# A change to a kernel

A Trainium2 kernel in Tile. Each change is traced through the code before it is run; then its result is given, and at the end why.

## The inputs

From the reference program:

~~~python
D_MODEL = 1024
BATCH = 1
SEQ = 256
DEPTH = 2
CTX_LEN = 256
GRID_W = 64
EPS = 1e-6
N_MOD = 6
A_HEADS = 8
A_DIM = 64
A_QBLOCK = 128
ROPE_THETA = 10000.0
B_HEADS = 8
B_DIM = 128
B_CHUNK = 64
SHORT_CONV = 5
C_WIDTH = 1024
C_BLOCKS = 16
LRU_C = 8.0
N_BRANCH = 3
P_HEADS = 8
P_KEYS = 128
P_EXPERTS = P_KEYS * P_KEYS
P_QDIM = 256
P_TOPK = 16
P_BLOCK = 128
A_QKV = 3 * A_HEADS * 2 * A_DIM
B_QKV = 3 * B_HEADS * B_DIM
IN_SPLITS = (A_QKV, B_QKV, B_HEADS * B_DIM, 2 * B_HEADS, 2 * B_HEADS, C_WIDTH, C_WIDTH, N_BRANCH * D_MODEL)
IN_WIDTH = A_QKV + B_QKV + B_HEADS * B_DIM + 4 * B_HEADS + 2 * C_WIDTH + N_BRANCH * D_MODEL
kernel_name = "hybrid_diffattn_gdn_rglru_peer_prefix_dit"
~~~

The reference program's inputs, by name, type and shape:

~~~text
x: float32 [1, 256, 1024]
c: float32 [1, 1024]
ctx: float32 [1, 256, 1024]
c_ctx: float32 [1024]
w_ada: float32 [2, 1024, 6144]
b_ada: float32 [2, 6144]
norm1_g: float32 [2, 1024]
norm2_g: float32 [2, 1024]
w_in: float32 [2, 1024, 12320]
attn_qn_g: float32 [2, 64]
attn_kn_g: float32 [2, 64]
lam_q1: float32 [2, 64]
lam_k1: float32 [2, 64]
lam_q2: float32 [2, 64]
lam_k2: float32 [2, 64]
attn_sub_g: float32 [2, 128]
gdn_conv_w: float32 [2, 5, 3072]
gdn_a_log: float32 [2, 2, 8]
gdn_dt_bias: float32 [2, 2, 8]
gdn_norm_g: float32 [2, 128]
lru_conv_w: float32 [2, 5, 1024]
lru_conv_b: float32 [2, 1024]
lru_w_r: float32 [2, 2, 16, 64, 64]
lru_b_r: float32 [2, 2, 1024]
lru_w_i: float32 [2, 2, 16, 64, 64]
lru_b_i: float32 [2, 2, 1024]
lru_lambda: float32 [2, 2, 1024]
w_branch: float32 [2, 3, 1024, 1024]
w_out: float32 [2, 1024, 1024]
peer_wq: float32 [2, 1024, 2048]
peer_subkeys: float32 [2, 8, 2, 128, 128]
peer_u: float32 [2, 16384, 1024]
peer_v: float32 [2, 16384, 1024]
~~~

## The kernel

This version passes the check below. Parts that the changes do not touch are left out, as marked.

~~~python
import math
from contextlib import ExitStack
import numpy as np
import concourse.bass as bass
from concourse import mybir
F32 = mybir.dt.float32
F32R = mybir.dt.float32r
BF16 = mybir.dt.bfloat16
I32 = mybir.dt.int32
U32 = mybir.dt.uint32
AF = mybir.ActivationFunctionType
ALU = mybir.AluOpType
AX = mybir.AxisListType
PSUM = bass.MemoryType.PSUM
P = 128
NTOK = 512
NC = 256
DEPTH = 2
EPS = 1e-6
CST = {}
_o = 0
for _n, _w in (("ident", 128), ("inclT0", 128), ("inclT1", 128), ("off64", 128), ("prot", 128), ("sel1", 16),
# ... lines 23 to 25 left out
CSTW = _o
B_AQ, B_AK, B_AV, B_BQ, B_BK, B_BV, B_Z, B_CX, B_CG, B_MG = 0, 8, 16, 24, 32, 40, 48, 56, 64, 72
class Net:
    def __init__(self, tc, ctx, I, out, dbg=None, stop=None):
        self.tc, self.nc, self.ctx, self.I, self.out = tc, tc.nc, ctx, I, out
# ... lines 31 to 35 left out
        pool = lambda name, **kw: ctx.enter_context(tc.tile_pool(name=name, **kw))
# ... lines 37 to 42 left out
    def nm(self, s):
        self.uid += 1
        return f"{s}_{self.uid}"
    def t(self, pool, shape, dt=F32, tag=None, bufs=1):
        return pool.tile(shape, dt, name=self.nm(tag), tag=tag, bufs=bufs)
    def mm(self):
        return self.t(self.pp, [P, 512], F32, "mm", 2)
    def acc(self):
        self.nacc += 1
        return self.t(self.pp, [P, 512], F32, "ac" + (self.th or "gx"[self.nacc % 2]), 1)
    def px(self):
        return self.t(self.pp, [P, 512], F32, "p" + (self.th or "x"), 2)
    def pg(self):
        return self.t(self.pp, [P, 512], F32, "pg", 2)
    th, nacc = None, 0
    def dbgout(self, name, ap):
        if name in self.dbg:
            self.nc.sync.dma_start(self.dbg[name], ap)
    def split(self, h, l, src, pool=False):
        self.S.copy(h, src)
        if pool:
            self.nc.gpsimd.tensor_tensor(l, src, h.bitcast(F32), ALU.subtract)
        else:
            self.V.tensor_tensor(l, src, h.bitcast(F32), ALU.subtract)
    def mm3(self, out, lh, ll, rh, rl, first, last):
        mm = self.T.matmul
        mm(out, lh, rh, start=first, stop=False)
        mm(out, lh, rl, start=False, stop=False)
        mm(out, ll, rh, start=False, stop=last)
    def rsqrt(self, pool, x, tag, n=3):
        V = self.V
        shp = list(x.shape)
        y = self.t(pool, shp, F32, tag + "y", 2)
        s = self.t(pool, shp, F32, tag + "s", 2)
        V.tensor_scalar(y.bitcast(I32), x.bitcast(I32), 1, None, ALU.arith_shift_right)
        V.tensor_scalar(y.bitcast(I32), y.bitcast(I32), -1.0, float(0x5F3759DF), ALU.mult, ALU.add)
        for _ in range(n):
            V.tensor_tensor(s, y, y, ALU.mult)
            V.scalar_tensor_tensor(s, s, -0.5, x, ALU.mult, ALU.mult)
            V.scalar_tensor_tensor(y, s, 1.5, y, ALU.add, ALU.mult)
        return y
    def wblock(self, dram):
        raw = self.t(self.wp, [P, 1024], F32, "wraw", 3)
        self.nc.sync.dma_start(raw, dram)
        wh = self.t(self.wp, [P, 1024], F32R, "wh", 2)
        wl = self.t(self.wp, [P, 1024], F32R, "wl", 2)
        self.wsum += self.wshare
        onp = self.wsum >= 1.0
        self.wsum -= 1.0 if onp else 0.0
        self.split(wh, wl, raw, onp)
        return wh, wl
    def tblock(self, ps, dram, t0, hl=None):
        hh, hlo = hl or (self.hh, self.hl)
        wh, wl = self.wblock(dram)
        for k in range(8):
            s = slice(k * P, (k + 1) * P)
            self.mm3(ps, wh[:, s], wl[:, s], hh[:, k, t0:], hlo[:, k, t0:], k == 0, k == 7)
    def consts(self):
        nc, V, cp = self.nc, self.V, self.cp
        c = cp.tile([P, CSTW], F32, name="cst")
        nc.sync.dma_start(c, self.I["cst"])
        self.C = {k: c[:, a:b] for k, (a, b) in CST.items()}
        self.identR = cp.tile([P, P], F32R, name="identR")
        V.tensor_copy(self.identR, self.C["ident"])
        self.selR = cp.tile([P, 32], F32R, name="selR")
        V.tensor_copy(self.selR, c[:, CST["sel1"][0]:CST["selh"][1]])
        self.onesR = cp.tile([P, P], F32R, name="onesR")
        ones = cp.tile([P, P], F32, name="ones")
        V.memset(ones, 1.0)
        self.ones = ones
        V.tensor_copy(self.onesR, ones)
        self.sel8 = cp.tile([8, 512], F32R, name="sel8R")
        with self.tc.tile_pool(name="s8p", bufs=1) as p:
            s8 = p.tile([8, 512], F32, name="s8")
            nc.sync.dma_start(s8, self.I["sel8"])
            V.tensor_copy(self.sel8, s8)
        self.mods = cp.tile([P, 2, 48, 2], F32, name="mods")
        self.q8 = cp.tile([P, 8], F32, name="q8")
        nc.sync.dma_start(self.q8, self.I["q8"])
    def ada_setup(self):
        nc, V, S = self.nc, self.V, self.S
        self.cs = self.cp.tile([P, 8, 2], F32, name="csil")
        nc.sync.dma_start(self.cs, self.I["cond"])
        self.bada = self.cp.tile([P, 2, 48], F32, name="bada")
        nc.sync.dma_start(self.bada, self.I["bada"].rearrange("l p m -> p l m"))
        th = self.cp.tile([P, 8, 2], F32, name="csth")
        S.activation(th, self.cs, AF.Tanh, scale=0.5)
        V.tensor_scalar(th, th, 0.5, 0.5, ALU.mult, ALU.add)
        V.tensor_tensor(self.cs, self.cs, th, ALU.mult)
    def ada(self, l, b):
        T = self.T
        ps = self.mm()
        for k in range(4):
            w = self.t(self.wp, [P, 2, 512], F32, "wraw", 3)
            self.nc.sync.dma_start(w, self.I["wada"][l, b, k])
            for i in range(2):
                T.matmul(ps[:2], self.cs[:, 2 * k + i], w[:, i], start=k + i == 0, stop=k + i == 4)
        row = self.t(self.wp, [2, 512], F32, "wl", 2)
        self.S.copy(row, ps[:2])
        pt = self.mm()[:, :8].rearrange("p (m c) -> p m c", c=2)
        for m in range(4):
            T.transpose(pt[:, m], row[:, m * P:(m + 1) * P], self.C["ident"][:2, :2])
        m = slice(4 * b, 4 * b + 4)
        self.V.tensor_tensor(self.mods[:, l, m], pt, self.bada[:, l, m].unsqueeze(2).to_broadcast([P, 4, 2]), ALU.add)
    def norm_sums(self, pool, x, t0, ks):
        self.r = lambda shape=None, dt=F32: self.t(pool, shape or [P, NTOK], dt, "hr", 8)
        if ks[0] == 0:
            self.nss = self.acc()
        for k in ks:
            self.ssq(x[:, k, t0:], self.nss[:8, :NTOK - t0], self.selR[:, 7:15], k == 0, k == 7)
    def hmod(self, pool, x, gname, l, mshift, mscale, t0):
        V, S = self.V, self.S
        g = self.t(pool, [P, 8], F32, "hg")
        self.nc.sync.dma_start(g, self.I[gname][l])
        A = self.t(pool, [P, 8, 2], F32, "hA")
        s0 = t0 // NC
        V.scalar_tensor_tensor(A[:, :, s0:], self.mods[:, l, 8 * mscale:8 * mscale + 8, s0:], 1.0,
                               g[:, :, None].to_broadcast([P, 8, 2 - s0]), ALU.add, ALU.mult)
        n = NTOK - t0
        rs = self.rowb(0, self.rows_rsqrt(self.nss[:8, :n], n, 1.0 / 1024, EPS), 0, n)
        self.hh = self.t(self.hp, [P, 8, NTOK], F32R, "hh")
        self.hl = self.t(self.hp, [P, 8, NTOK], F32R, "hl")
        for k in range(8):
            h = self.r([P, n])
            V.tensor_tensor(h, x[:, k, t0:], rs, ALU.mult)
            for sgi in range(s0, 2):
                a, b = sgi * NC - t0, (sgi + 1) * NC - t0
                S.activation(h[:, a:b], h[:, a:b], AF.Identity, scale=A[:, k, sgi:sgi + 1],
                             bias=self.mods[:, l, 8 * mshift + k, sgi:sgi + 1])
            self.split(self.hh[:, k, t0:], self.hl[:, k, t0:], h)
    def mixer(self, l, need):
        nc, V, S, T, I = self.nc, self.V, self.S, self.T, self.I
        self.l, self.need = l, need
        self.T0 = 0 if need else NC
        self.mgd = self.tc.dram_tile([P, 24, NTOK], F32, name=self.nm("mg"))
        self.ysd = [self.tc.dram_tile([P, 8, NTOK], F32, name=self.nm(f"ys{k}")) for k in range(3)]
        with ExitStack() as es:
            pool = lambda name: es.enter_context(self.tc.tile_pool(name=self.nm(name), bufs=1))
            mp, ring = pool("mx"), pool("ring")
            self.r = lambda shape=None, dt=F32: self.t(ring, shape or [P, NTOK], dt, "t" + self.th, self.RING[self.th])
            self.rg = lambda: self.t(ring, [P, 4, P], F32, "rg", 5)
            self.th = "g"
            self.mix_params(mp, l)
            self.gdn_gates(mp, l)
            gp, ap = pool("gdn"), pool("att")
            gs = [lambda j=j: self.merge_gate(ring, l, j) for j in range(24)]
            ad = [lambda b=b: self.ada(l, b) for b in range(4, 12)]
            if need:
                ad += [lambda b=b: self.ada(l + 1, b) for b in range(4)]
            g = self.chain(*(self.gdn_group(gp, l, i) for i in range(4)))
            x = self.chain(*(u for h in range(8) for u in (self.lru_chunk(l, h), self.att_head(ap, l, h))))
            f = self.chain(*(self.calls(us[i:i + 1]) for i in range(24) for us in (gs, ad)))
            self.weave(g, x, f, (24 + len(ad)) / 36)
            self.th = None
    RING = {"g": 6, "x": 8}
    RATE = {"in": (0.7, 0.07), "inv": (7, 5), "lev": (1, 0.25), "scan": (0.45, 0.12), "fin": (0.7, 0)}
    @staticmethod
    def chain(*gens):
        for g in gens:
            yield from g
    @staticmethod
    def calls(fs):
        for f in fs:
            f()
            yield
    def weave(self, g, x, f, fs):
        due = [0.0, 0.0]
        for kind in self.units(g, "g"):
            for i, (t, k) in enumerate(((x, 1.0), (f, fs))):
                due[i] += k * self.RATE[kind][i]
                n = int(due[i])
                due[i] -= n
                for _ in zip(range(n), self.units(t, "x")):
                    pass
        for _ in self.units(self.chain(f, x), "x"):
            pass
    def units(self, gen, th):
        while True:
            self.th = th
            u = next(gen, self)
            if u is self:
                return
            yield u
    def merge_gate(self, pool, l, j):
        T0, N = self.T0, NTOK - self.T0
        ps = self.mm()
        self.tblock(ps[:, :N], self.I["win"][l, B_MG + j], T0)
        th = self.t(pool, [P, N], F32, "mth", 1)
        self.S.activation(th, ps[:, :N], AF.Tanh, scale=0.5)
        self.nc.sync.dma_start(self.mgd[:, j, T0:], th)
    def mix_params(self, mp, l):
        nc, V, S, I = self.nc, self.V, self.S, self.I
        ld = lambda name, shape: self._ld(mp, name, shape, l)
        self.qkg = ld("qkg", [P, 2])
        self.subg = ld("subg", [P, 1])
        self.gcw = ld("gcw", [P, 24, 5])
        self.galog = ld("galog", [96, 2])
        self.gng = ld("gng", [P, 1])
        self.lcw = ld("lcw", [P, 8, 5])
        self.lcb = ld("lcb", [P, 8])
        self.lb = ld("lb", [P, 8, 4])
        self.llam = ld("llam", [P, 8, 2])
        lam_init = 0.8 - 0.6 * math.exp(-0.3 * l)
        V.tensor_scalar(self.subg, self.subg, 1.0 - lam_init, None, ALU.mult)
        V.tensor_scalar(self.gng, self.gng, 0.5, None, ALU.mult)
        V.tensor_scalar(self.lb, self.lb, 0.5, None, ALU.mult)
        lam4 = mp.tile([P, 4, 64], F32, name=self.nm("lam4"), tag="lam4")
        nc.sync.dma_start(lam4, I["lam4"][l].partition_broadcast(P))
        e = mp.tile([P, 2], F32, name=self.nm("lame"), tag="lame")
        for i in range(2):
            V.tensor_tensor_reduce(lam4[:, 2 * i], lam4[:, 2 * i], lam4[:, 2 * i + 1], 1.0, 0.0, ALU.mult, ALU.add, e[:, i:i + 1])
        S.activation(e, e, AF.Exp)
        self.nlam = mp.tile([P, 1], F32, name=self.nm("nlam"), tag="nlam")
        V.tensor_tensor(self.nlam, e[:, 1:2], e[:, 0:1], ALU.subtract)
        V.tensor_scalar(self.nlam, self.nlam, -lam_init, None, ALU.add)
        x = mp.tile([P, 8, 2], F32, name=self.nm("spx"), tag="spx")
        V.tensor_scalar(x, self.llam, -1.0, None, ALU.mult)
        sp = self.softplus(mp, x, "lsp")
        self.ch = mp.tile([P, 8, 2], F32, name=self.nm("ch"), tag="ch")
        V.tensor_scalar(self.ch, sp, -4.0, None, ALU.mult)
        self.nch = mp.tile([P, 8, 2], F32, name=self.nm("nch"), tag="nch")
        V.tensor_scalar(self.nch, sp, 4.0, None, ALU.mult)
    def _ld(self, mp, name, shape, l):
        t = mp.tile(shape, F32, name=self.nm(name), tag=name)
        self.nc.sync.dma_start(t, self.I[name][l])
        return t
    def softplus(self, pool, x, tag):
        V, S = self.V, self.S
        shp = list(x.shape)
        mk = lambda s: self.t(pool, shp, F32, tag + s)
        e, z, z2, p = mk("e"), mk("z"), mk("w"), mk("p")
        S.activation(e, x, AF.Abs)
        S.activation(e, e, AF.Exp, scale=-1.0)
        V.tensor_scalar(z, e, 2.0, None, ALU.add)
        V.reciprocal(z, z)
# ... lines 278 to 286 left out
    def gdn_gates(self, mp, l):
        nc, V, S, T, I = self.nc, self.V, self.S, self.T, self.I
        mk = lambda shape, tag, dt=F32: self.t(mp, shape, dt, tag)
        raw = self.t(self.wp, [P, 8, 96], F32, "wraw", 3)
        nc.sync.dma_start(raw, I["wba"][l])
        wh, wl = self.t(self.wp, [P, 8, 96], F32R, "wh", 2), self.t(self.wp, [P, 8, 96], F32R, "wl", 2)
        self.split(wh, wl, raw)
        ps = self.mm()
        for k in range(8):
            self.mm3(ps[:96], wh[:, k], wl[:, k], self.hh[:, k], self.hl[:, k], k == 0, k == 7)
        with self.tc.tile_pool(name=self.nm("gg"), bufs=1) as gp:
            bT = self.t(gp, [16, NTOK], F32, "bT")
            S.activation(bT, ps[:16], AF.Tanh, scale=0.5)
            V.tensor_scalar(bT, bT, 0.5, 0.5, ALU.mult, ALU.add)
            x = self.t(gp, [96, NTOK], F32, "gx")
            V.tensor_scalar(x, ps[:96], self.galog[:, 1:2], None, ALU.add)
            na = mk([96, 1], "na")
            S.activation(na, self.galog[:, 0:1], AF.Exp)
            V.tensor_scalar(na, na, -1.0, None, ALU.mult)
            sp = self.softplus(gp, x, "gsp")
            V.tensor_scalar(sp, sp, na, None, ALU.mult)
            G = self.t(gp, [96, 4, P], F32, "gG")
            D = self.t(gp, [96, 4, P], F32, "gD")
# ... lines 310 to 319 left out
            self.Gn, self.edl, self.bN, self.nbe = mk([P, 4, 16], "Gn"), mk([P, 4, 16], "edl"), mk([P, 4, 16], "bN"), mk([P, 4, 16], "nbe")
            self.nbN, self.nGn = mk([P, 4, 16], "nbN"), mk([P, 4, 16], "nGn")
            eg = self.t(gp, [P, 4, 16], F32, "eg")
            idt = self.C["ident"]
            for src, n, dst in ((G, 96, self.Gn), (D, 96, self.edl), (bT.rearrange("p (a b) -> p a b", a=4), 16, self.bN)):
                pt = self.px().rearrange("p (a b) -> p a b", a=4)
                for c in range(4):
                    T.transpose(pt[:, c, :n], src[:, c], idt[:n, :n])
                if n == 16:
                    S.copy(dst, pt[:, :, :n])
                else:
                    S.copy(dst[:, :, 0:8], pt[:, :, 32:40])
                    S.copy(dst[:, :, 8:16], pt[:, :, 64:72])
            V.tensor_scalar(self.nbN, self.bN, -1.0, None, ALU.mult)
            V.tensor_scalar(self.nGn, self.Gn, -1.0, None, ALU.mult)
            S.activation(self.edl, self.edl, AF.Exp)
            S.activation(eg, self.Gn, AF.Exp)
            for d in range(2):
                ed = eg[:, :, 8 * d:8 * d + 8]
                if d == 0:
                    V.scalar_tensor_tensor(self.nbe[:, :, 0:8], ed, -1.0, self.bN[:, :, 0:8], ALU.mult, ALU.mult)
                else:
                    V.tensor_scalar(self.nbe[:, :, 8:16], ed, -1.0, None, ALU.mult)
    def conv(self, ps, w, n, seg0, out, bias=None):
        V = self.V
        ns = 2 - seg0
        xs = self.r([P, n])
        self.S.copy(xs, ps[:, :n])
        x, o = (ap.rearrange("p (s t) -> p s t", s=ns) for ap in (xs, out))
        if bias is None:
            V.tensor_scalar(o, x, w[:, 2:3], None, ALU.mult)
        else:
            V.tensor_scalar(o, x, w[:, 2:3], bias, ALU.mult, ALU.add)
        for j in (0, 1, 3, 4):
            a, b = max(0, 2 - j), min(NC, NC + 2 - j)
            V.scalar_tensor_tensor(o[:, :, a:b], x[:, :, a + j - 2:b + j - 2], w[:, j:j + 1], o[:, :, a:b], ALU.mult, ALU.add)
    def ssq(self, x, ps, sel, first, last):
        n = x.shape[-1]
        sq, qh, ql = self.r([P, n]), self.r([P, n], F32R), self.r([P, n], F32R)
        self.S.activation(sq, x, AF.Square)
        self.split(qh, ql, sq)
        self.T.matmul(ps, sel, qh, start=first, stop=False)
        self.T.matmul(ps, sel, ql, start=False, stop=last)
    def rows_rsqrt(self, ps, n, scale, eps, post=None):
        V, S, T = self.V, self.S, self.T
        idt = self.C["ident"]
        c = n // P
        x8 = self.r([8, n])
        S.copy(x8, ps)
        pt = self.px().rearrange("p (a b) -> p a b", a=4)
        for k in range(c):
            T.transpose(pt[:, k, :8], x8[:, k * P:(k + 1) * P], idt[:8, :8])
        x = self.t(self.sp, [P, 4, 8], F32, "rqx", 2)[:, :c]
        V.tensor_scalar(x, pt[:, :c, :8], scale, eps, ALU.mult, ALU.add)
        y = self.rsqrt(self.sp, x, "rq")
        if post is not None:
            V.tensor_tensor(y, y, post[:, None, :].to_broadcast([P, c, 8]), ALU.mult)
        pb = self.px()
        for k in range(c):
            T.transpose(pb[:8, k * P:(k + 1) * P], y[:, k], idt)
        h, lo = self.r([8, n], F32R), self.r([8, n], F32R)
        self.split(h, lo, pb[:8, :n])
        return h, lo
    def rowb(self, row, hl, lo, hi):
        b = self.px()
        h, lw = hl
        n = h.shape[0]
        lhs = self.identR[:n, row:row + 1].to_broadcast([n, P])
        self.T.matmul(b[:, :hi - lo], lhs, h[:, lo:hi], start=True, stop=False)
        self.T.matmul(b[:, :hi - lo], lhs, lw[:, lo:hi], start=False, stop=True)
        return b[:, :hi - lo]
    def gdn_group(self, gp, l, g):
        nc, V, S, T, I = self.nc, self.V, self.S, self.T, self.I
        mk = lambda shape, tag, dt=F32, bufs=1: self.t(gp, shape, dt, tag, bufs)
        idt = self.C["ident"]
        T0 = self.T0
        c0 = T0 // P
        N = NTOK - T0
        v4 = lambda ap: ap.rearrange("p (a b) -> p a b", b=P)
        qT, kT = mk([P, 2, NTOK], "qT"), mk([P, 2, NTOK], "kT")
        kN, vN = mk([P, 2, 4, P], "kN"), mk([P, 2, 4, P], "vN")
        ss = self.acc()
        for hh in range(2):
            h = 2 * g + hh
            for w in (1, 0, 2):
                t0 = T0 if w == 0 else 0
                n = NTOK - t0
                ps = self.mm()
                self.tblock(ps[:, :n], I["win"][l, (B_BQ, B_BK, B_BV)[w] + h], t0)
                cv, th = self.r([P, n]), self.r([P, n])
                self.conv(ps, self.gcw[:, 8 * w + h], n, t0 // NC, cv)
                S.activation(th, cv, AF.Tanh, scale=0.5)
                if w == 2:
                    vT = self.r()
                    V.scalar_tensor_tensor(vT, th, 1.0, cv, ALU.add, ALU.mult)
                    pt = self.px()
                    for c in range(4):
                        T.transpose(pt[:, c * P:(c + 1) * P], vT[:, c * P:(c + 1) * P], idt)
                    S.activation(vN[:, hh].rearrange("p a b -> p (a b)"), pt, AF.Copy, scale=0.5)
                else:
                    dst = (qT, kT)[w][:, hh, t0:]
                    V.scalar_tensor_tensor(dst, th, 1.0, cv, ALU.add, ALU.mult)
                    row = 2 * hh + w
                    self.ssq(dst, ss[:8, t0:], self.selR[:, 7 - row:15 - row], hh == 0 and w == 1, hh == 1 and w == 0)
                yield "in"
        rs = self.rows_rsqrt(ss[:8], NTOK, 1.0, 4 * EPS, self.q8)
        for hh in range(2):
            for w in range(2):
                t0 = T0 if w == 0 else 0
                dst = (qT, kT)[w][:, hh, t0:]
                V.tensor_tensor(dst, dst, self.rowb(2 * hh + w, rs, t0, NTOK), ALU.mult)
            pt = self.px()
            for c in range(4):
                T.transpose(pt[:, c * P:(c + 1) * P], kT[:, hh, c * P:(c + 1) * P], idt)
            S.copy(kN[:, hh].rearrange("p a b -> p (a b)"), pt)
            yield "in"
        W, X = mk([P, 16, P], "W"), mk([P, 16, P], "X")
        QK, qg = mk([P, 4, 4, P], "QK"), mk([P, 4, 4, P], "qg")
        egl = mk([P, 4, 4], "egl", F32, 2)
        for hh in range(2):
            h = 2 * g + hh
            Ws = []
            for d in range(2):
                hd = 2 * hh + d
                hc = slice(8 * d + h, 8 * d + h + 1)
                gr = v4(self.rowb(32 + 32 * d + h, (self.Gh, self.Gl), 0, NTOK))
                E, EG = self.rg(), self.rg()
                e0 = c0 if d == 0 else 0
                for c in range(e0, 4):
                    V.tensor_scalar(E[:, c], gr[:, c], self.Gn[:, c, hc], 0.0, ALU.subtract, ALU.min)
                Ew = E
                if d == 0:
                    Ew = self.rg()
                    for c in range(4):
                        S.activation(Ew[:, c], gr[:, c], AF.Relu, bias=self.nGn[:, c, hc])
                    S.activation(Ew, Ew, AF.Exp, scale=-1.0)
                S.activation(EG, gr, AF.Exp)
                S.activation(E[:, e0:], E[:, e0:], AF.Exp)
                edge = P - 1 if d == 0 else 0
                V.tensor_copy(egl[:, hd].unsqueeze(2), EG[:, :, edge:edge + 1])
                V.tensor_tensor(qg[:, hd, c0:], v4(qT[:, hh])[:, c0:], EG[:, c0:], ALU.mult)
                m = self.C[f"inclT{d}"][:, None, :].to_broadcast([P, 4 - c0, P])
                V.tensor_tensor(QK[:, hd, c0:], E[:, c0:], m, ALU.mult)
                Ws.append(Ew)
                yield "in"
            pkk, pkq = v4(self.pg()), v4(self.pg())
            for c in range(4):
                kc = kT[:, hh, c * P:(c + 1) * P]
                T.matmul(pkk[:, c], kc, kc, start=True, stop=True)
                if c >= c0:
                    T.matmul(pkq[:, c], kc, qT[:, hh, c * P:(c + 1) * P], start=True, stop=True)
            for d in range(2):
                hd = 2 * hh + d
                hc = slice(8 * d + h, 8 * d + h + 1)
                for c in range(4):
                    V.scalar_tensor_tensor(W[:, hd * 4 + c], pkk[:, c], self.nbN[:, c, hc], Ws[d][:, c], ALU.mult, ALU.mult)
                V.tensor_tensor(QK[:, hd, c0:], QK[:, hd, c0:], pkq[:, c0:], ALU.mult)
            yield "in"
        self.unit_inverse(gp, W, X)
        yield "inv"
        yield from self.gdn_levels(gp, W, X)
        for hh in range(2):
            h = 2 * g + hh
            St = [None, None]
            seen = set()
            for si in range(4):
                for d in range(2):
                    hd = 2 * hh + d
                    c = ((0, 1, 2, 3), (1, 0, 3, 2))[d][si]
                    cs = slice(c * P, (c + 1) * P)
                    hc = slice(8 * d + h, 8 * d + h + 1)
                    b = self.pg()
                    bc = self.bN[:, c, hc]
                    R = vN[:, hh, c]
                    if d == 0:
                        R = mk([P, P], "R0", F32, 1)
                        S.activation(R, vN[:, hh, c], AF.Copy, scale=bc)
                    if si:
                        T.matmul(b[:, 0:P], kT[:, hh, cs], St[d], start=True, stop=True)
                        R2 = mk([P, P], "R", F32, 2)
                        V.scalar_tensor_tensor(R2, b[:, 0:P], self.nbe[:, c, hc], R, ALU.mult, ALU.add)
                        R = R2
                    T.matmul(b[:, P:2 * P], X[:, hd * 4 + c], R, start=True, stop=True)
                    vn = mk([P, P], "vn", F32, 2)
                    if d == 0:
                        S.copy(vn, b[:, P:2 * P])
                    else:
                        S.activation(vn, b[:, P:2 * P], AF.Copy, scale=bc)
                    if si < 3:
                        kd = mk([P, P], "kd", F32, 2)
                        S.activation(kd, kN[:, hh, c], AF.Copy, scale=self.edl[:, c, hc])
                        T.matmul(b[:, 3 * P:], kd, vn, start=True, stop=True)
                        S2 = mk([P, P], "S", F32, 4)
                        if si == 0:
                            S.copy(S2, b[:, 3 * P:])
                        else:
                            V.scalar_tensor_tensor(S2, St[d], egl[:, hd, c:c + 1], b[:, 3 * P:], ALU.mult, ALU.add)
                    if c >= c0:
                        po = b[:, 2 * P:3 * P]
                        if si:
                            T.matmul(po, St[d], qg[:, hd, c], start=True, stop=False)
                        T.matmul(po, vn, QK[:, hd, c], start=si == 0, stop=True)
                        o = qT[:, hh, cs]
                        if c in seen:
                            V.tensor_tensor(o, o, po, ALU.add)
                        else:
                            S.copy(o, po)
                            seen.add(c)
                    if si < 3:
                        St[d] = S2
                    yield "scan"
        so = self.acc()
        for hh in range(2):
            self.ssq(qT[:, hh, T0:], so[:8, :N], self.selR[:, 7 - hh:15 - hh], hh == 0, hh == 1)
        rs = self.rows_rsqrt(so[:8, :N], N, 1.0 / P, EPS)
        yield "fin"
        for hh in range(2):
            h = 2 * g + hh
            ps = self.mm()
            self.tblock(ps[:, :N], I["win"][l, B_Z + h], T0)
            th, y = self.r([P, N]), self.r([P, N])
            S.activation(th, ps[:, :N], AF.Tanh, scale=0.5)
            V.scalar_tensor_tensor(th, th, 1.0, ps[:, :N], ALU.add, ALU.mult)
            V.scalar_tensor_tensor(y, qT[:, hh, T0:], self.gng, self.rowb(hh, rs, 0, N), ALU.mult, ALU.mult)
            V.tensor_tensor(y, y, th, ALU.mult)
            nc.sync.dma_start(self.ysd[1][:, h, T0:], y)
            yield "fin"
    def unit_inverse(self, gp, W, X):
        nc, V = self.nc, self.V
        d1 = self.tc.dram_tile([4, 16, 32, 32], F32, name=self.nm("dblk"))
        d2 = self.tc.dram_tile([4, 16, 32, 32], F32, name=self.nm("dinv"))
        for b in range(4):
            s = slice(32 * b, 32 * b + 32)
            nc.sync.dma_start(d1[b].rearrange("u i j -> i u j"), W[s, :, s])
        nc.gpsimd.memset(X, 0.0)
        A = self.t(gp, [64, 32, 32], F32, "inv")
        tm = self.t(gp, [64, 272], F32, "invt", 1)
        nc.sync.dma_start(A, d1.rearrange("b u i j -> (b u) i j"))
        nc.gpsimd.affine_select(A, A, [[1, 32], [-1, 32]], ALU.is_gt, 0.0, base=0, channel_multiplier=0)
        nc.gpsimd.memset(A.rearrange("p i j -> p (i j)")[:, ::33], 1.0)
        for j in range(1, 31):
            m = 31 - j
            t = tm[:, :m * j].rearrange("p (a b) -> p a b", b=j)
            nc.gpsimd.tensor_tensor(t, A[:, j + 1:, j:j + 1].to_broadcast([64, m, j]), A[:, j:j + 1, :j].to_broadcast([64, m, j]),
                                    ALU.mult)
            nc.gpsimd.tensor_tensor(A[:, j + 1:, :j], A[:, j + 1:, :j], t, ALU.add)
        nc.sync.dma_start(d2.rearrange("b u i j -> (b u) i j"), A)
        for b in range(4):
            s = slice(32 * b, 32 * b + 32)
            nc.sync.dma_start(X[s, :, s], d2[b].rearrange("u i j -> i u j"))
    def gdn_levels(self, gp, W, X):
        V, S, T = self.V, self.S, self.T
        mk = lambda shape, tag, bufs=1: self.t(gp, shape, F32, tag, bufs)
        idt = self.C["ident"]
        v4 = lambda ap: ap.rearrange("p (a b) -> p a b", a=4)
        H = 64
        lo, up = slice(0, H), slice(H, P)
        for hd in range(4):
            d = hd % 2
            us = slice(4 * hd, 4 * hd + 4)
            Wu, Xu = W[:, us], X[:, us]
            pt = v4(self.pg())
            for c in range(4):
                T.transpose(pt[:, c], Xu[:, c], idt)
            xt = self.rg()
            S.copy(xt, pt)
            B = self.rg()
            V.tensor_tensor(B, Wu, self.C["off64"][:, None, :].to_broadcast([P, 4, P]), ALU.mult)
            pp = v4(self.pg())
            for c in range(4):
                T.matmul(pp[:, c], B[:, c], xt[:, c], start=True, stop=True)
            p = self.rg()
            S.copy(p, pp)
            pf, pq = v4(self.pg()), v4(self.pg())
            xs = mk([P, 4, H], "xs", 2)
            p2 = mk([H, 4, H], "p2", 2)
            for c in range(4):
                if d == 0:
                    T.matmul(pf[:, c], Xu[:, c], p[:, c], start=True, stop=True)
                    T.matmul(pq[lo, c, lo], p[lo, c, lo], Xu[lo, c, lo], start=True, stop=True)
                else:
                    T.matmul(pf[:, c], p[:, c], Xu[:, c], start=True, stop=True)
                    T.matmul(pq[up, c, lo], Xu[up, c, up], p[up, c, up], start=True, stop=True)
            if d == 0:
                V.tensor_tensor(xs[lo], Xu[lo, :, lo], pq[lo, :, lo], ALU.add)
                V.tensor_tensor(Xu, xt, pf, ALU.add)
                r22 = lambda c: Xu[up, c, up]
            else:
                V.tensor_tensor(xs[up], xt[up, :, up], pq[up, :, lo], ALU.add)
                V.tensor_tensor(Xu, Xu, pf, ALU.add)
                r22 = lambda c: xs[up, c]
            pr = v4(self.pg())
            for c in range(4):
                T.matmul(pr[lo, c, lo], Wu[up, c, lo], r22(c), start=True, stop=True)
            S.copy(p2, pr[lo, :, lo])
            for c in range(4):
                if d == 0:
                    T.matmul(pr[lo, c, up], xs[lo, c], p2[:, c], start=True, stop=True)
                else:
                    T.matmul(pr[up, c, lo], p2[:, c], Xu[lo, c, lo], start=True, stop=True)
            if d == 0:
                S.copy(Xu[lo, :, up], pr[lo, :, up])
            else:
                S.copy(Xu[up, :, lo], pr[up, :, lo])
            yield "lev"
    def lru_chunk(self, l, m):
        nc, V, S, T, I = self.nc, self.V, self.S, self.T, self.I
        T0, N = self.T0, NTOK - self.T0
        ps = self.mm()
        self.tblock(ps, I["win"][l, B_CX + m], 0)
        xc, xh, xl = self.r(), self.r(None, F32R), self.r(None, F32R)
        self.conv(ps, self.lcw[:, m], NTOK, 0, xc, self.lcb[:, m:m + 1])
        self.split(xh, xl, xc)
        yield
        raw = self.t(self.wp, [P, 4, P], F32, "wraw", 3)
        nc.sync.dma_start(raw, I["lw"][l, m])
        wh, wl = self.t(self.wp, [P, 4, P], F32R, "wh", 2), self.t(self.wp, [P, 4, P], F32R, "wl", 2)
        self.split(wh, wl, raw)
        hs = []
        for d in range(2):
            th = []
            for i in range(2):
                pg = self.px()
                j = 2 * d + i
                self.mm3(pg, wh[:, j], wl[:, j], xh, xl, True, True)
                t = self.r()
                S.activation(t, pg, AF.Tanh, scale=0.5, bias=self.lb[:, m, j:j + 1])
                th.append(t)
            ch, nch = self.ch[:, m, d:d + 1], self.nch[:, m, d:d + 1]
            a, ta = self.r(), self.r()
            S.activation(a, th[0], AF.Exp, scale=ch, bias=ch)
            S.activation(ta, th[0], AF.Tanh, scale=nch, bias=nch)
            q = th[0]
            S.activation(q, a, AF.Square)
            V.scalar_tensor_tensor(q, q, 1.0, ta, ALU.add, ALU.mult)
            S.activation(q, q, AF.Sqrt, scale=0.25)
            b = th[1]
            V.scalar_tensor_tensor(b, b, 1.0, xc, ALU.add, ALU.mult)
            V.tensor_tensor(b, b, q, ALU.mult)
            h = self.r()
            if d == 0:
                V.tensor_tensor_scan(h, a, b, 0.0, ALU.mult, ALU.add)
            else:
                rv = lambda t, s: t[:, s * NC:(s + 1) * NC][:, ::-1]
                V.tensor_tensor_scan(rv(h, 0), rv(a, 0), rv(b, 0), 0.0, ALU.mult, ALU.add)
                V.tensor_tensor_scan(rv(h, 1), rv(a, 1), rv(b, 1), h[:, 0:1], ALU.mult, ALU.add)
            hs.append(h)
            yield
        pg = self.mm()
        self.tblock(pg[:, :N], I["win"][l, B_CG + m], T0)
        x = pg[:, :N]
        g, y = self.r([P, N]), self.r([P, N])
        S.activation(g, x, AF.Gelu_apprx_tanh)
        V.tensor_tensor(y, hs[0][:, T0:], hs[1][:, T0:], ALU.add)
        V.tensor_tensor(y, y, g, ALU.mult)
        nc.sync.dma_start(self.ysd[2][:, m, T0:], y)
        yield
    def att_head(self, ap, l, h):
        nc, V, S, T, I = self.nc, self.V, self.S, self.T, self.I
        mk = lambda shape, tag, dt=F32, bufs=1: self.t(ap, shape, dt, tag, bufs)
        idt = self.C["ident"]
        T0, N = self.T0, NTOK - self.T0
        raw = mk([P, 2, NTOK], "araw")
        ss = self.acc()
        for w in (1, 0):
            t0 = T0 if w == 0 else 0
            ps = self.mm()
            self.tblock(ps[:, :NTOK - t0], I["win"][l, (B_AQ, B_AK)[w] + h], t0)
            S.copy(raw[:, w, t0:], ps[:, :NTOK - t0])
            self.ssq(raw[:, w, t0:], ss[:8, t0:], self.selR[:, 22 - 2 * w:30 - 2 * w], w == 1, w == 0)
        rs = self.rows_rsqrt(ss[:8], NTOK, 1.0 / 64, EPS)
        hl = []
        for w in range(2):
            t0 = T0 if w == 0 else 0
            pb = self.px()
            sl = self.sel8[:, w * P:(w + 1) * P]
            T.matmul(pb[:, t0:], sl, rs[0][:, t0:], start=True, stop=False)
            T.matmul(pb[:, t0:], sl, rs[1][:, t0:], start=False, stop=True)
            x = raw[:, w]
            V.scalar_tensor_tensor(x[:, t0:], x[:, t0:], self.qkg[:, w:w + 1], pb[:, t0:], ALU.mult, ALU.mult)
            pr = self.px()
            xl = x[:, NC:]
# ... lines 702 to 706 left out
            xh_, xl_ = mk([P, NTOK], f"qkh{w}", F32R), mk([P, NTOK], f"qkl{w}", F32R)
            self.split(xh_[:, t0:], xl_[:, t0:], x[:, t0:])
            hl.append((xh_, xl_))
        yield
        ps = self.mm()
        self.tblock(ps, I["win"][l, B_AV + h], 0)
# ... lines 713 to 718 left out
        self.split(vh, vl, pt)
        yield
        oA = mk([P, NTOK], "oA")
        (qh, ql), (kh, kl) = hl
        for sg in range(T0 // NC, 2):
# ... lines 724 to 726 left out
            for qi in range(2):
# ... lines 728 to 747 left out
                self.split(ah[:, :kc, qs], al[:, :kc, qs], pt[:, :kc])
                yield
            po = self.px()[:, :NC]
            for c in range(kc):
                cs = slice(c * P, (c + 1) * P)
                self.mm3(po, vh[:, cs], vl[:, cs], ah[:, c], al[:, c], c == 0, c == kc - 1)
            S.copy(oA[:, sg * NC:(sg + 1) * NC], po)
        so = self.acc()
        self.ssq(oA[:, T0:], so[:8, :N], self.selR[:, 7:15], True, True)
        rs = self.rows_rsqrt(so[:8, :N], N, 1.0 / P, EPS)
        y = self.r([P, N])
        V.scalar_tensor_tensor(y, oA[:, T0:], self.subg, self.rowb(0, rs, 0, N), ALU.mult, ALU.mult)
        nc.sync.dma_start(self.ysd[0][:, h, T0:], y)
        yield
    def merge(self, l, x, npool):
        nc, V, S, I = self.nc, self.V, self.S, self.I
        T0, N = self.T0, NTOK - self.T0
        with self.tc.tile_pool(name=self.nm("mg"), bufs=1) as p:
# ... lines 766 to 768 left out
            for k in (2, 1, 0):
# ... lines 770 to 774 left out
                for d in range(8):
                    pb = (self.mm, self.acc)[d % 2]()
                    th = mk([P, N], "mth", F32, 4)
                    nc.sync.dma_start(th, self.mgd[:, 8 * k + d, T0:])
# ... lines 779 to 794 left out
    def residual(self, src, x, gate, T0):
        for sg in range(T0 // NC, 2):
            a, b = sg * NC, (sg + 1) * NC
            self.V.scalar_tensor_tensor(x[:, a:b], src[:, a - T0:b - T0], gate[:, sg:sg + 1], x[:, a:b], ALU.mult, ALU.add)
    def peer(self, l, T0, x):
        N = NTOK - T0
        gd = self.tc.dram_tile([N // self.TS, P, P, self.TS], F32, name=self.nm("gate"))
        hd = self.tc.dram_tile([self.REARLY, P, N], F32, name=self.nm("early"))
        with self.tc.tile_pool(name=self.nm("gel"), bufs=1) as gl:
            with self.tc.tile_pool(name=self.nm("rt"), bufs=1) as rp:
                self.route(rp, l, T0, N, gd, gl, hd)
            with self.tc.tile_pool(name=self.nm("pv"), bufs=1) as vp:
                self.experts(vp, gl, l, T0, N, gd, hd, x)
    REARLY = 64
    TS = 32
    def expert_h(self, gl, l, j, T0, N):
        ps = self.mm()[:, :N]
        self.tblock(ps, self.I["u"][l, j], T0)
        e = self.t(gl, [P, N], F32, "ge", 4)
        self.S.activation(e, ps, AF.Gelu_apprx_tanh)
        return e
    def early(self, gl, l, T0, N, hd, n):
        self.wshare = 0.0
        for j in range(self.jearly, min(self.REARLY, self.jearly + n)):
            self.nc.gpsimd.dma_start(hd[j], self.expert_h(gl, l, j, T0, N))
        self.jearly += n
        self.wshare = 0.0
    def route(self, rp, l, T0, N, gd, gl, hd):
        nc, V, S, T, I = self.nc, self.V, self.S, self.T, self.I
        mk = lambda shape, tag, dt=F32, bufs=1: self.t(rp, shape, dt, tag, bufs)
        idt, iota = self.C["ident"], self.C["iota"]
        NG = N // P
# ... lines 827 to 830 left out
        def top16(vals, idx, src, work):
            V.max(vals[:, 0:8], src)
            V.max_index(idx[:, 0:8], vals[:, 0:8], src)
            V.match_replace(work, vals[:, 0:8], src, -3.0e38)
            V.max(vals[:, 8:16], work)
            V.max_index(idx[:, 8:16], vals[:, 8:16], work)
        tv, ti = mk([P, NG, 16, 16], "tv"), mk([P, NG, 16, 16], "ti", U32)
        ss = self.acc()
        for hc in range(16):
            ps = self.mm()[:, :N]
# ... lines 841 to 843 left out
            if hc == 8:
                ssl, ss = ss, self.acc()
            row = hc % 8
            self.ssq(q, ss[:8, :N], self.selR[:, 7 - row:15 - row], row == 0, row == 7)
# ... lines 848 to 864 left out
        def select(g):
            V.tensor_tensor(tv[:, g], tv[:, g], rsN[:, g].unsqueeze(2).to_broadcast([P, 16, 16]), ALU.mult)
            bv, bi = mk([P, 8, 16], "bv"), mk([P, 8, 16], "bi", U32)
            for h in range(8):
# ... lines 869 to 871 left out
                top16(bv[:, h], bi[:, h], cand.rearrange("p a b -> p (a b)"), cw)
                yield
            gt, gs = mk([P, 8, 16], "gt"), mk([P, 8], "gs")
            V.tensor_tensor(gt, bv, bv[:, :, 0:1].to_broadcast([P, 8, 16]), ALU.subtract)
# ... lines 876 to 882 left out
            for w in range(2):
# ... lines 884 to 895 left out
                sel.append(ix)
                yield
            pt = self.px().rearrange("p (a b) -> p a b", a=4)
            for k, src in enumerate((sel[0], sel[1], gt.rearrange("p a b -> p (a b)"))):
# ... lines 900 to 905 left out
        for n in range(0, N, 4):
            if n % P == 0:
                nxt = select(n // P + 1) if n + P < N else iter(())
            if n % self.TS == 0:
                st = mk([P, P, self.TS], "st", F32, 2)
            pg = (self.px, self.pg, self.acc)[n // 4 % 3]().rearrange("p (a b) -> p a b", a=4)
            a4 = mk([P, 4, P], "oa", F32, 4)
            for k in range(self.OV):
# ... lines 914 to 917 left out
            for k in range(4):
                b = mk([P, P], "ob", F32, 8)
                V.tensor_scalar(b, iota, iT[:, 1, n + k:n + k + 1], iT[:, 2, n + k:n + k + 1], ALU.is_equal, ALU.mult)
                T.matmul(pg[:, k], a4[:, k], b, start=True, stop=True)
            m = n % self.TS
            S.copy(st[:, :, m:m + 4].rearrange("p j n -> p n j"), pg)
            if m + 4 == self.TS:
                nc.scalar.dma_start(gd[n // self.TS], st)
            if n % P % 8 == 0:
                next(nxt, None)
            if n % P == P - 4:
                for _ in nxt:
# ... lines 930 to 933 left out
    EV = 8
    OV = 2
    def gates(self, vp, N, gd, j):
        gt = self.t(vp, [P, N // self.TS, 4, self.TS], F32, "pgt", 2)
        self.nc.sync.dma_start(gt, gd[:, :, j:j + 4].rearrange("c i j n -> i c j n"))
        return gt
    def expert_terms(self, vp, gl, l, j, T0, N, hd, gt, nb):
        nc, I = self.nc, self.I
        mk = lambda shape, tag, dt=F32, bufs=1: self.t(vp, shape, dt, tag, bufs)
# ... lines 943 to 956 left out
    def experts(self, vp, gl, l, T0, N, gd, hd, x):
        nc, V, T = self.nc, self.V, self.T
        mk = lambda shape, tag, dt=F32, bufs=1: self.t(vp, shape, dt, tag, bufs)
        D = [slice(d * P, (d + 1) * P) for d in range(8)]
        order = [*range(self.REARLY, P), *range(self.REARLY)]
        if N == NC:
            LOOK = 1
            banks = [self.acc(), self.acc(), self.px(), self.px()]
            z = mk([P, P], "zero", F32R)
            V.tensor_scalar(z, self.identR.bitcast(F32), 0.0, None, ALU.mult)
# ... lines 967 to 969 left out
            for i in range(-LOOK, P):
# ... lines 971 to 978 left out
                for d in range(8):
                    ps = banks[d // 2][:, d % 2 * NC:d % 2 * NC + NC]
                    for t, (v, a) in enumerate(((vh, ah), (vh, al), (vl, ah))):
                        T.matmul(ps, v[:, D[d]], a, start=False, stop=i == P - 1 and d % 2 == 1 and t == 2)
            out = [banks[d // 2][:, d % 2 * NC:d % 2 * NC + NC] for d in range(8)]
        else:
            GB = 4
            acc = mk([P, 8, N], "pacc")
            for jg in order[::GB]:
                gt = self.gates(vp, N, gd, jg)
                ts = [self.expert_terms(vp, gl, l, j, T0, N, hd, gt, GB) for j in range(jg, jg + GB)]
                for d in range(8):
                    ps = self.acc()[:, :N]
                    for b, (vh, vl, ah, al) in enumerate(ts):
                        self.mm3(ps, vh[:, D[d]], vl[:, D[d]], ah, al, b == 0, b == GB - 1)
                    if jg == order[0]:
                        V.tensor_copy(acc[:, d], ps)
                    else:
                        V.tensor_tensor(acc[:, d], acc[:, d], ps, ALU.add)
            out = [acc[:, d] for d in range(8)]
        for d in range(8):
            self.residual(out[d], x[:, d], self.mods[:, l, 40 + d], T0)
            if l == DEPTH - 1:
                nc.sync.dma_start(self.out[:, d], x[:, d, T0:])
    def run(self):
# ... lines 1004 to 1007 left out
        pool = lambda n: self.tc.tile_pool(name=self.nm(n), bufs=1)
# ... lines 1009 to 1040 left out
def build(tc, I, out, dbg=None, stop=None):
    with ExitStack() as ctx:
        net = Net(tc, ctx, I, out, dbg, stop)
        net.run()
def prepare(i):
    f = lambda a: np.ascontiguousarray(a)
    L, D = DEPTH, 1024
    A = {}
    kc = lambda w: w.reshape(8, P, w.shape[1] // P, P).transpose(2, 1, 0, 3).reshape(w.shape[1] // P, P, 8 * P)
    col = lambda v, n: v.reshape(L, n, P).transpose(0, 2, 1)
    X = np.concatenate([i["ctx"][0], i["x"][0]], 0)
# ... lines 1052 to 1065 left out
    A["qkg"] = np.stack([np.tile(i["attn_qn_g"], (1, 2)), np.tile(i["attn_kn_g"], (1, 2))], 2)
# ... lines 1067 to 1119 left out
    put("cos", np.tile(np.cos(a64), (2, 1)))
    put("sin", np.tile(np.sin(a64), (2, 1)))
# ... lines 1122 to 1131 left out
def kernel(**inputs):
    import concourse.bacc as bacc
    import concourse.tile as tile
    from concourse.bass_utils import run_bass_kernel_spmd
    nc = bacc.Bacc("TRN2", target_bir_lowering=False, num_devices=1)
    arrays = prepare({k: np.asarray(v) for k, v in inputs.items()})
    aps = {k: nc.dram_tensor(f"in_{k}", a.shape, mybir.dt.from_np(a.dtype), kind="ExternalInput").ap() for k, a in arrays.items()}
    out = nc.dram_tensor("out_0", (P, 8, NC), F32, kind="ExternalOutput").ap()
# ... lines 1140 to 1145 left out
~~~

## The check

Each version is built for the chip and then run in the instruction-level simulator with its race detector on. The run must end, and the outputs must be finite and agree with the reference within bounds. A version can fail by a data race, a semaphore race, a deadlock, NaN or inf, wrong values, a read of memory that it has not written, or a refusal by the build. The simulator fills memory that was never written with NaN and refuses most reads of bytes that still belong to an earlier tile. Tile gives a tile its slot at its first write; tiles of one tag take their slots in the order in which the code first writes them, while other ready work may be reordered; a deadlock over slots is found when the kernel is built. The race detector takes semaphore waits and drains, with what follows from them, as order. Queue order serves between TensorE's matmuls and transposes, except in the row-tile case below; on another engine it does not order a compute instruction's write after an earlier compute instruction's read, whatever the distance. It also counts as data races, when nothing orders them, two engines on one PSUM bank and 32-partition quadrant, reads included; two matmuls from different row tiles of one tiling mode into one bank and quadrant; and two Pool instructions in which different Q7 cores both read or both write the same 16 partitions, the cores being counted from each operand's start partition. A wait on an engine's compute instruction covers its earlier compute instructions. Most reads of SBUF or PSUM bytes last written under another tensor's name are refused, padding included.

## Change 1, to the kernel above

~~~diff
--- before.py
+++ after.py
@@ -189,12 +189,25 @@
             ad = [lambda b=b: self.ada(l, b) for b in range(4, 12)]
             if need:
                 ad += [lambda b=b: self.ada(l + 1, b) for b in range(4)]
-            g = self.chain(*(self.gdn_group(gp, l, i) for i in range(4)))
+            g = self.gdn(gp, l)
             x = self.chain(*(u for h in range(8) for u in (self.lru_chunk(l, h), self.att_head(ap, l, h))))
             f = self.chain(*(self.calls(us[i:i + 1]) for i in range(24) for us in (gs, ad)))
             self.weave(g, x, f, (24 + len(ad)) / 36)
             self.th = None
     RING = {"g": 6, "x": 8}
+    def gdn(self, gp, l):
+        last = iter(())
+        for i in range(4):
+            cur = self.gdn_group(gp, l, i)
+            u = None
+            while u != "fin":
+                v = next(last, None)
+                if v:
+                    yield v
+                u = next(cur)
+                yield u
+            last = cur
+        yield from last
     RATE = {"in": (0.7, 0.07), "inv": (7, 5), "lev": (1, 0.25), "scan": (0.45, 0.12), "fin": (0.7, 0)}
     @staticmethod
     def chain(*gens):
@@ -396,7 +409,7 @@
         c0 = T0 // P
         N = NTOK - T0
         v4 = lambda ap: ap.rearrange("p (a b) -> p a b", b=P)
-        qT, kT = mk([P, 2, NTOK], "qT"), mk([P, 2, NTOK], "kT")
+        kT = mk([P, 2, NTOK], "kT")
         kN, vN = mk([P, 2, 4, P], "kN"), mk([P, 2, 4, P], "vN")
         ss = self.acc()
         for hh in range(2):
@@ -404,6 +417,8 @@
             for w in (1, 0, 2):
                 t0 = T0 if w == 0 else 0
                 n = NTOK - t0
+                if hh == 0 and w == 0:
+                    qT = mk([P, 2, NTOK], "qT")
                 ps = self.mm()
                 self.tblock(ps[:, :n], I["win"][l, (B_BQ, B_BK, B_BV)[w] + h], t0)
                 cv, th = self.r([P, n]), self.r([P, n])
@@ -417,7 +432,7 @@
                         T.transpose(pt[:, c * P:(c + 1) * P], vT[:, c * P:(c + 1) * P], idt)
                     S.activation(vN[:, hh].rearrange("p a b -> p (a b)"), pt, AF.Copy, scale=0.5)
                 else:
-                    dst = (qT, kT)[w][:, hh, t0:]
+                    dst = (kT if w else qT)[:, hh, t0:]
                     V.scalar_tensor_tensor(dst, th, 1.0, cv, ALU.add, ALU.mult)
                     row = 2 * hh + w
                     self.ssq(dst, ss[:8, t0:], self.selR[:, 7 - row:15 - row], hh == 0 and w == 1, hh == 1 and w == 0)
@@ -488,7 +503,7 @@
                     c = ((0, 1, 2, 3), (1, 0, 3, 2))[d][si]
                     cs = slice(c * P, (c + 1) * P)
                     hc = slice(8 * d + h, 8 * d + h + 1)
-                    b = self.pg()
+                    b = (self.acc if (2 * si + d) % 3 == 2 else self.pg)()
                     bc = self.bN[:, c, hc]
                     R = vN[:, hh, c]
                     if d == 0:
@@ -528,6 +543,7 @@
                     if si < 3:
                         St[d] = S2
                     yield "scan"
+        yield "fin"
         so = self.acc()
         for hh in range(2):
             self.ssq(qT[:, hh, T0:], so[:8, :N], self.selR[:, 7 - hh:15 - hh], hh == 0, hh == 1)
@@ -543,7 +559,7 @@
             V.scalar_tensor_tensor(y, qT[:, hh, T0:], self.gng, self.rowb(hh, rs, 0, N), ALU.mult, ALU.mult)
             V.tensor_tensor(y, y, th, ALU.mult)
             nc.sync.dma_start(self.ysd[1][:, h, T0:], y)
-            yield "fin"
+        yield "fin"
     def unit_inverse(self, gp, W, X):
         nc, V = self.nc, self.V
         d1 = self.tc.dram_tile([4, 16, 32, 32], F32, name=self.nm("dblk"))
~~~

### Trace

1. The hunks, in order.
 - mixer: `g = self.chain(...)` becomes `g = self.gdn(gp, l)`.
 - New generator `gdn`, which runs the tail of group i-1 (`last`) alternately with the head of group i (`cur`).
 - gdn_group head: `qT` is no longer made beside `kT`. Tag "qT", one slot, [P, 2, 512].
 - gdn_group loop: `qT = mk(...)` at `hh == 0 and w == 0`.
 - Same loop: `dst = (kT if w else qT)[:, hh, t0:]`.
 - Scan: `b` comes from `self.acc` (tag "acg", one bank) when `(2 * si + d) % 3 == 2`, else from tag "pg" (two banks).
 - A `yield "fin"` is added before `so = self.acc()`.
 - The last `yield "fin"` moves out of the `hh` loop.

2. Units of one group. The w loop gives 6 "in", the normalisation 2, the E and pkk part 6, then "inv" 1, "lev" 4, "scan" 16. The fins are: before `so`; after `rows_rsqrt`; after both output heads. That is three, and the old code also had three (one, then one per head). Every kind yielded is a key of `RATE`, so `self.RATE[kind][i]` is defined. The totals fed to x and f per group are unchanged.

3. `gdn` by hand.
 - i=0: `last = iter(())`, so `next(last, None)` gives None and nothing is yielded for it. cur runs through 35 units to its first "fin"; the loop ends; `last` is group 0.
 - i=1, trip 1: `next(last)` runs `so`, its two ssq and `rows_rsqrt` of group 0. Then `next(cur)` runs hh=0, w=1 of group 1.
 - Trip 2: last runs both output heads and yields the third fin; cur runs hh=0, w=0.
 - Trip 3: last is exhausted, v is None, and cur alone runs w=2. It continues alone to its own first fin.
 - i=3 ends likewise, and `yield from last` emits group 3's two remaining fins.
 Can `next(cur)` raise StopIteration? Each group yields "fin" before it ends, and the loop stops at the first, so it cannot.

4. Thread name. `units` sets `self.th = th` before every `next(gen, self)`, and `gdn` yields after each inner step. Each resumption of `last` or `cur` therefore happens with th = "g", and `acc`, `px` and `r` pick "acg", "pg" and "tg" throughout. An x unit between them sets "x", but "g" is set again before the next g step.

5. qT, one slot. Group 0's last reads are `qT[:, hh, T0:]` in the output heads, trip 2 first half. Group 1's first write is `V.scalar_tensor_tensor(dst, ...)` at w=0, trip 2 second half. Would it have broken at w=1? At w=1 `dst` is kT only, and the conditional expression does not evaluate `qT`, so no unbound name arises. Later uses, `(qT, kT)[w]` in the normalisation and `v4(qT[:, hh])`, come after the w=0 trip. Each generator has its own local `qT`, so group 0's tail keeps its own tile. The read precedes the new tile's first write in the code, and Tile makes the new owner wait for it.

6. kT, kN, vN, one slot each. Group 1 first writes kT in trip 1, when group 0 has finished its scan, the last place that reads kT, kN, vN, QK, qg or X. The tail reads none of these; it reads qT, gng, rs and the z projection. Nothing in the tail belongs to one of these tags.

7. "acg", one bank. The order of first writes across the seam is: scan `b` tiles of group 0, then `so` (trip 1, first half), then group 1's `ss` (trip 1, second half). `so` is last read by `S.copy(x8, ps)` in `rows_rsqrt`, within the same half trip. `ss` is held from w=1 to group 1's `rows_rsqrt`, six units on. Does trip 2 ask for another acc while `ss` is held? The output heads use `self.mm()` and `rowb`, which takes `px` ("pg"), so no. The added fin before `so` is what puts `so` ahead of `ss`; no cycle forms.

8. Scan banks. 2*si+d runs 0..7 and the remainder is 2 at 2 and 5, so (si=1, d=0) and (si=2, d=1) use acg, the rest pg. By then `ss` has been read by `rows_rsqrt`, and `so` is written only after the scan. For index 2, b[:, 0:P], b[:, P:2P], 3P: and 2P:3P are each written before being read. The readers of a b tile all stand in its own iteration: `R2`, `vn`, `S2` and `o`. So an acg tile at index 5 waits only for instructions coded earlier. The mix of PE writes with ScalarE and VectorE reads in one bank is the PSUM hazard that the Trainium skill's PSUM page describes. The tile is a single tensor in one bank, and Tile serialises same-bank pairs of engines in a tensor.

9. Accumulation bits in acg. The PSUM page states that a first matmul clears the bank's bits in the quadrants it writes. After `ss` or `so` with M=8, only quadrant 0 has recent bits; a scan tile's first matmul has `start=True` over all 128 partitions. In `po` with si>0, `start=True` then `start=False` follow each other in code with no other start between. `ss` begins with `start=True` at hh=0, w=1, which covers all 512 columns, since t0=0 there; w=0 then adds on 256: or on all. Only `[:8]` is read, so old scan bytes in other partitions are never read.

10. Ring "tg", six slots. The pair rs (`h`, `lo`) of group 0 now lives across group 1's first unit. That unit asks, in write order, for xs, cv, th, sq, qh, ql: six tiles beside two held. Does this deadlock? Slots come from a free pool: h, lo, xs, cv, th make 5 and sq fills 6. xs is released once conv has read it, cv and th once `dst` is written, all coded before qh is written. Then h, lo, sq, qh, ql make 5. In trip 2: h, lo, th, y make 4; the next head's th and y fit in 6 and earlier ones drain through the ysd DMA. A strict rotation would place qh on h's slot. But the x ring already excludes strict rotation: xc is held in `lru_chunk` past eight later "tx" tiles, with 8 slots, and is read in d=1. At no point do six live tiles all need later code.

11. Other shared tags. `rqx`, `rqy`, `rqs` hold nothing across the seam. Group 1's w=1 unit uses no px, so it asks for no pg tile in trip 1. `mm` has two banks; each ps is consumed in its unit. wh and wl are held across yields only by `lru_chunk`, one of two slots, leaving one for the transient weight blocks in any interleaving. The order of `wsum` steps could move only which engine does a subtraction, and with `wshare` at 0.0 it moves nothing. No new tag or bytes appear, and `unit_inverse` with its Pool work is untouched. Parts of `__init__` are left out, but no pool is resized.

12. Output. `self.ysd[1][:, h, T0:]` uses each generator's own g, so heads 0..7 are each written once; the last two come from `yield from last`. With need false, T0=256 and N=256: `so[:8, :N]`, two transposes, and `rowb(hh, rs, 0, N)` agree. Dropping the yield between heads only makes the two heads one unit.

13. Weighing. Nothing found fails. The riskiest new access is the rs pair held in "tg" across the next group's first unit, closed by the count of 5 to 6 live tiles in step 10; next is the single acg bank, closed by `so` being written and read before `ss`. The forecast is that the version will pass.

Verdict before the run: it passes the check (chance of passing: 90 in 100).

### Result

The version passed the check.

## Why change 1 passed

A near version deadlocked:

~~~text
DeadlockException: Deadlock detected!
Tile X_1531_6608 (needed by I-6957, InstMemset from kernel.py::568) is waiting for a slot of tag 'X' of pool 'gdn_129' (bufs=1); all of that tag's slots are held by X_890_3842.
Tile qT_732_3114 (needed by I-3277, InstTensorScalarPtr from kernel.py::434) is waiting for a slot of tag 'qT' of pool 'gdn_129' (bufs=1); all of that tag's slots are held by qT_131_554.
Tile mm_806_3476 (needed by I-3483, InstMatmult from kernel.py::69) is waiting for a slot of tag 'mm' of pool 'ps' (bufs=2); all of that tag's slots are held by mm_784_3358, mm_797_3427.
[cut]
~~~

From that version to this one:

~~~diff
--- before.py
+++ after.py
@@ -410,5 +410,5 @@
         N = NTOK - T0
         v4 = lambda ap: ap.rearrange("p (a b) -> p a b", b=P)
-        qT, kT = mk([P, 2, NTOK], "qT"), mk([P, 2, NTOK], "kT")
+        kT = mk([P, 2, NTOK], "kT")
         kN, vN = mk([P, 2, 4, P], "kN"), mk([P, 2, 4, P], "vN")
         ss = self.acc()
@@ -418,4 +418,6 @@
                 t0 = T0 if w == 0 else 0
                 n = NTOK - t0
+                if hh == 0 and w == 0:
+                    qT = mk([P, 2, NTOK], "qT")
                 ps = self.mm()
                 self.tblock(ps[:, :n], I["win"][l, (B_BQ, B_BK, B_BV)[w] + h], t0)
@@ -431,5 +433,5 @@
                     S.activation(vN[:, hh].rearrange("p a b -> p (a b)"), pt, AF.Copy, scale=0.5)
                 else:
-                    dst = (qT, kT)[w][:, hh, t0:]
+                    dst = (kT if w else qT)[:, hh, t0:]
                     V.scalar_tensor_tensor(dst, th, 1.0, cv, ALU.add, ALU.mult)
                     row = 2 * hh + w
@@ -558,5 +560,5 @@
             V.tensor_tensor(y, y, th, ALU.mult)
             nc.sync.dma_start(self.ysd[1][:, h, T0:], y)
-            yield "fin"
+        yield "fin"
     def unit_inverse(self, gp, W, X):
         nc, V = self.nc, self.V
~~~

The seam between groups could break most easily at tag "qT", which has one slot. The rule, given with the check, is that a tile takes its slot at its first write, and that tiles of one tag are first written in code order. A reader of the old tile that is coded after the new tile's first write is therefore safe only if it can be moved ahead of that write.

In this version the old group's tail takes two `next(last, None)` calls: first `so` and `rows_rsqrt`, then both output heads. Group 1's first qT write, the `V.scalar_tensor_tensor(dst, ...)` of `hh == 0`, `w == 0`, is in trip 2 after both heads. The closing `yield "fin"`, now outside the `hh` loop, puts it there.

The near version yielded after each head. Head 0 then ran in trip 2 and head 1 in trip 3, so the new write was coded before head 1's read of `qT[:, hh, T0:]`. That read could not be moved ahead: it writes `y`, a "tg" tile first written after the `sq`, `qh` and `ql` of the `w == 0` unit, and those wait for the new qT. The message names this pair: `qT_732_3114`, needed by I-3277, waits while `qT_131_554` holds the slot. Its position fits that `V.scalar_tensor_tensor`. The waits on `mm` and `X` likely follow from it.

By the first-write rule, moving `mk([P, 2, NTOK], "qT")` alone would not cure this, and the move looks unnecessary. Neither is shown by a run.

On a chip. No chip run of this version is shown, and a pass in the simulator leaves that open.

The trace in hindsight. The forecast was right. Step 5 decided it: both heads read the old qT before the new first write.

Step 12, "only makes the two heads one unit": it also moves head 1's qT read from trip 3 to trip 2, ahead of that write. Step 13 therefore ranked "the rs pair" riskiest, where the near run shows qT.

Step 7, "is what puts `so` ahead of `ss`": without the added fin, the first fin would follow `rows_rsqrt`, so `so` would still come first.

Step 9, "only quadrant 0 has recent bits": scan matmuls over 128 partitions set the others, and an 8-row start does not clear them; harmless, since scan tiles restart.

The pass settles the "tg" and "acg" doubts for the build. Step 11's `mm` claim rested partly on left-out att_head lines.

To carry over. When generators that share a one-slot tag are interleaved, list trip by trip the old tile's last read and the new tile's first write. A yield between two readers can push one of them behind that write and deadlock the build.
